# A change to a kernel

A Trainium2 kernel in raw Bass. Each change is traced through the code before it is run; then its result is given, and at the end why.

## The inputs

From the reference program:

~~~python
D_MODEL = 1024
BATCH = 1
SEQ = 256
DEPTH = 1
ATT_Q_HEADS = 8
ATT_KV_HEADS = 2
ATT_HEAD_DIM = 64
WINDOW = 128
ATT_BLOCK = 128
GLA_HEADS = 4
GLA_DK = 64
GLA_DV = 128
GLA_GATE_RANK = 16
GLA_GATE_NORMALIZER = 16.0
GLA_CHUNK = 64
N_EXPERTS = 32
TOP_K = 4
D_EXPERT = 1024
SWIGLU_LIMIT = 7.0
SWIGLU_ALPHA = 1.702
MOE_BLOCK = 128
NORM_EPS = 1e-6
ATT_WIDTH = ATT_Q_HEADS * ATT_HEAD_DIM
ATT_KV_WIDTH = ATT_KV_HEADS * ATT_HEAD_DIM
GLA_K_WIDTH = GLA_HEADS * GLA_DK
GLA_V_WIDTH = GLA_HEADS * GLA_DV
MIX_WIDTH = ATT_WIDTH + GLA_V_WIDTH
IN_SPLITS = (ATT_WIDTH, ATT_KV_WIDTH, ATT_KV_WIDTH, GLA_K_WIDTH, GLA_K_WIDTH, GLA_V_WIDTH, GLA_V_WIDTH, GLA_GATE_RANK)
IN_WIDTH = 2 * ATT_WIDTH + 2 * ATT_KV_WIDTH + 2 * GLA_K_WIDTH + 2 * GLA_V_WIDTH + GLA_GATE_RANK - ATT_WIDTH
HEAD_DIM = 64
NSA_HEADS = 4
NSA_W = NSA_HEADS * HEAD_DIM
NSA_CMP_LEN = 32
NSA_CMP_STRIDE = 16
NSA_CMP_HIDDEN = 256
NSA_SEL_BLOCK = 64
NSA_TOPN = 16
NSA_WINDOW = 512
MOBA_HEADS = 4
BIG = 1e9
def setup_inputs(seed=0):
    out = dict(first_inputs(seed))
    for name, value in second_inputs(seed + 1).items():
        if name != "x":
            out[name + "_2"] = value
    for name, value in third_inputs(seed + 2).items():
        if name != "x":
            out[name + "_3"] = value
    return out
def setup_inputs(seed=0):
    import zlib
    import numpy as np
    out = dict(_drawn_inputs(seed))
    spreads = {}
    factors = {'g_post_mix': 2.821,
     'g_post_ffn': 5.619,
     'sinks': 3.042,
     'b_mlp1': 4.62,
     'b_mlp2': 5.574,
     'c_3': 8.0,
     'w_ada_3': 8.0,
     'b_ada_3': 8.0,
     'norm1_3': 8.0,
     'norm2_3': 8.0,
     'w_in_3': 8.0,
     'w_ret_o_3': 8.0,
     'q_norm_3': 8.0,
     'kv_norm_3': 8.0,
     'w_uq_3': 8.0,
     'w_ukv_3': 8.0,
     'w_mla_o_3': 8.0,
     'w_out_3': 8.0,
     'w_grp_3': 8.0,
     'b_grp_3': 64.0,
     'w_exp_3': 8.0,
     'b_exp_3': 64.0,
     'w1_3': 8.0,
     'w3_3': 8.0,
     'w2_3': 8.0,
     'final_norm_3': 7.933}
    for name, (base, spread) in spreads.items():
        noise = np.random.default_rng([zlib.crc32(name.encode()), seed]).standard_normal(out[name].shape)
        drawn = base * np.exp(spread * noise) if base else spread * noise
        out[name] = __import__('jax').numpy.asarray(drawn.astype(out[name].dtype))
    for name, factor in factors.items():
        out[name] = (out[name] * factor).astype(out[name].dtype)
    return out
~~~

## The kernel

This version passes the check below. Parts that the changes do not touch are left out, as marked.

~~~python
from contextlib import ExitStack
import numpy as np
import concourse.bass as bass
from concourse import mybir
F32 = mybir.dt.float32
ALU = mybir.AluOpType
ACT = mybir.ActivationFunctionType
AX = mybir.AxisListType
P = 128
S = 256
NT = S // P
D = 1024
KT = D // P
# ... lines 14 to 18 left out
CONVW = 31
FF2 = 4096
SLOTS = 3
SLAB = 4096
BANK = 512
# ... lines 24 to 27 left out
PASSES = E1 + TOP1 * S // C1
# ... lines 29 to 38 left out
BLK, PART = 16, 4
NBLK, NPART = S // BLK, BLK // PART
# ... lines 41 to 52 left out
    first, end, first_slab, release, product, slab = {}, {}, {}, [], 0, 0
# ... lines 54 to 60 left out
        end[name] = product
# ... lines 62 to 82 left out
    before = np.broadcast_to((e[None, :] < e[:, None]).reshape(1, -1), (P, 1024))
# ... lines 84 to 110 left out
def build(nc, I, out, rel_scratch, dbg=None):
    first, end, first_slab, release = product_plan()
    landed = landed_plan()
    with ExitStack() as ctx:
        def sb(name, shape):
            return ctx.enter_context(nc.sbuf_tensor(name, shape, F32))
        def sem(name):
            return ctx.enter_context(nc.semaphore(name))
# ... lines 119 to 121 left out
        HTY = sb("HTY", [P, SLAB])
        HT = HTY[:, 0:KT * S].rearrange("p (k s) -> p k s", k=KT)
        Y = HTY[:, KT * S:].rearrange("p (a d) -> p a d", a=NT)
# ... lines 125 to 133 left out
        ident = sb("ident", [P, P])
# ... lines 135 to 147 left out
        scr = sb("scr", [P, 13312])
        ps = ctx.enter_context(nc.psum_tensor("ps", [P, 8, BANK], F32))
        def shaped(v, shape):
            names = "abcd"[:len(shape)]
            if len(shape) == 1:
                return v
            return v.rearrange(f"p ({' '.join(names)}) -> p {' '.join(names)}",
                               **{k: s for k, s in zip(names, shape)})
        def carve(base, *shape):
            n = int(np.prod(shape))
            assert base + n <= 13312, (base, shape)
            return shaped(scr[:, base:base + n], shape)
# ... lines 160 to 175 left out
        relv = Y[0:8, 1, 0:BANK]
        onehot = Y[0:33, 1, BANK:2 * BANK]
        slab_landed = [sem(f"slab_landed{i}") for i in range(SLOTS)]
        product_ready, product_free = sem("product_ready"), sem("product_free")
        consts_landed, first_landed = sem("consts_landed"), sem("first_landed")
        vec_landed = [sem(f"vec_landed{i}") for i in range(GVSLOTS)]
        vec_used = sem("vec_used")
        zeros_ready = sem("zeros_ready")
        rel_stored, rel_landed = sem("rel_stored"), sem("rel_landed")
        moe1_params_landed = sem("moe1_params_landed")
        block2_params_landed, tables_landed, before_landed = sem("block2_params"), sem("tables"), sem("before_landed")
        x_landed, stored = sem("x_landed"), sem("stored")
        dve_step, act_step = sem("dve_step"), sem("act_step")
        var_ready, std_ready = sem("var_ready"), sem("std_ready")
        cond_ready, h1_ready, abs_ready, glog_ready, loglog_ready = (sem(n) for n in (
            "cond_ready", "h1_ready", "abs_ready", "glog_ready", "loglog_ready"))
        mix_ready, h2_ready, route_shift, route_exp, gates_ready = (sem(n) for n in (
            "mix_ready", "h2_ready", "route_shift", "route_exp", "gates_ready"))
        m1 = {n: sem("m1_" + n) for n in (
# ... lines 195 to 197 left out
        m1_up = [sem(f"m1_up{b}") for b in range(2)]
        m1_landed = [sem(f"m1_landed{i}") for i in range(6)]
        m3 = {n: sem("m3_" + n) for n in (
# ... lines 201 to 208 stand in the diff
            "ret_scores", "ret_decayed", "ret_out", "ret_copied", "ret_ready", "mlarope_ready"))
        ret_gated, merge_ready, u2_ready, final_ready, mla_ready, convsilu_ready = (sem(n) for n in (
            "ret_gated", "merge_ready", "u2_ready", "final_ready", "mla_ready", "convsilu_ready"))
        att = {n: sem("att_" + n) for n in (
            "scores", "scores_read", "shift", "probs", "turned", "turned_copied", "out", "out_read", "sink")}
        lin = {n: sem("lin_" + n) for n in (
            "cum", "qdiff", "qexp", "queries", "kexp", "keys", "keys_used", "ddiff", "dexp", "sub", "diag", "diag_used", "tiles",
            "merged", "out", "read")}
        sS, sP, sPT = carve(6400, 4, S), carve(7424, 4, S), carve(8448, 2, 4, P)
        BIASR, BIASCR, flip = carve(6400, 8, S), carve(8448, NT, 4, NCMP), carve(8704, P)
        ada_bias, ada_quarters = scr[0:6 * D // P, 6144:6144 + P], carve(6272, P)
        Q1, AV = carve(0, 4, S), carve(1024, NT, P)
        GQ, GK = carve(1280, 2, S), carve(1792, 2, S)
        GVV, GG = carve(2304, NT, BANK), carve(3328, NT, BANK)
        GA, GZ, GL, CUM = carve(4352, S), carve(4608, 2, S), carve(5120, 2, S), carve(5632, 2, S)
        b1row = scr[:, 0:BANK]
        b2row = scr[0:E1, 2560:3584]
# ... lines 226 to 233 left out
        gatesT = scr[0:E1, 3776:4032]
# ... lines 235 to 239 left out
        cmp1, cmp2, before = carve(9664, 32, 32), carve(10688, 32, 32), carve(11776, 32, 32)
        SEL, PROD = carve(512, PASSES, E1), shaped(MOD[:, 0, 0:PASSES // 2 * E1], (PASSES // 2, E1))
        m1_slabs = [shaped(ring[:, j, :], (KT, BANK)) for j in range(3)] + [
            MOD[:, 1:5, :].rearrange("p m (h n) -> p (m h) n", h=2), shaped(HTY[:, :], (KT, BANK)), carve(9216, KT, BANK)]
# ... lines 244 to 250 stand in the diff
        KS = shaped(HTY[:, 0:1536], (3, 2, S))
        Q2, QM = carve(0, 2, S), carve(512, 2, S)
# ... lines 253 to 257 left out
        cmp_b1 = [scr[32 * (kv + 1):32 * (kv + 1) + 1, 13056:13312] for kv in range(2)]
        cw2, pww = carve(12288, 2, 2, 64), carve(12544, 2, S)
# ... lines 260 to 266 stand in the diff
        HG_KD, LQ2 = carve(0, 2, 2, S), carve(1024, 2, NBLK, BLK)
        HG_AT = carve(1824, 4, S), carve(3520, 4, P)
        FFT = carve(0, 32, S)
        RQ, RK = carve(0, 8, S), carve(2048, 8, S)
        RV, RG = carve(4096, NT, D), carve(6144, NT, D)
# ... lines 272 to 275 left out
        MG1, MG2 = carve(0, NT, D), MOD[:, 0:2, :]
        QNT, QPE, KNT, VV = carve(0, 8, S), carve(2048, 2, 4, S), carve(4096, 8, S), carve(9472, NT, D)
        YM = carve(0, NT, D)
# ... lines 279 to 283 left out
        PT3, GSUB, GJOB = scr[0:C, 1280:1536], carve(1536, SUBS, PG3), carve(1560, TURNS)
        GE3 = carve(1600, NT, (ROUNDS * G3 + 1) * PG3)
        zero_row = scr[0:1, 1824:2336]
        XG3, hT3 = carve(5120, KT, C), carve(5888, 2, 4 * C)
        sil3, aS3 = carve(6656, 2, F3), carve(7168, 2, F3)
        YS3, PICK3 = scr[0:C, 7680:8704], carve(8704, NT, 2 * C)
        m3_slabs = [shaped(v.rearrange("p k n -> p (k n)"), (2, KT, F3)) for v in m1_slabs[0:4]] + [
            shaped(v.rearrange("p k n -> p (k n)"), (4, D)) for v in m1_slabs[4:]]
# ... lines 292 to 304 left out
        n_window, n_nsa = 4, 8
        def bias_of(u, pair):
# ... lines 307 to 314 left out
            return m[:, k0:S].unsqueeze(1).to_broadcast([P, 2, nk])
# ... lines 316 to 331 left out
        lin_diag = ps[:, 7, S:S + 8 * PART].rearrange("p (t h i) -> p t h i", t=NT, h=4)
# ... lines 333 to 339 left out
        def _(sp):
# ... lines 341 to 347 left out
            def load(s, dst, src):
                sp.dma_start(dst, src).then_inc(slab_landed[s % SLOTS], 16)
            def column_slabs(w, bounds, view=kpn):
                for lo, hi in zip(bounds, bounds[1:]):
                    s = slab()
                    load(s, slot(s, KT, hi - lo), view(w[:, lo:hi]))
            with nc.allow_non_contiguous_dma("short vectors"):
                for dst, src in ((cvec[:, 0, :], I["c"][0].rearrange("(p k) -> p k", k=KT)),
                                 (cvec[:, 1, :], I["c_3"][0].rearrange("(p k) -> p k", k=KT)),
                                 (ada_bias, I["b_ada"][0].rearrange("(n c) -> n c", c=P)), (ident[:, :], I["c_ident"])):
                    sp.dma_start(dst, src).then_inc(first_landed, 16)
            sp.dma_start(X[:, :, :], I["x"][0].rearrange("(a p) n -> p a n", p=P)).then_inc(x_landed, 16)
            def ada_view(ap):
                return ap.rearrange("(p k) n -> p k n", k=KT)
            wide = list(range(0, 6 * D + 1, BANK))
# ... lines 363 to 403 left out
            for grp in range(2):
# ... lines 405 to 407 left out
                for half in range(2):
                    dst = shaped(ring[:, s % SLOTS, 2304:3072], (3, 4, 64))[:, :, :, 32 * half:32 * half + 32]
                    c = P + 32 * (1 - half)
                    for k in range(3):
                        load(s, dst[:, k], pe_cols[:, k, 4 * grp:4 * grp + 4, c:c + 32])
# ... lines 413 to 448 left out
        def _(pool):
            n = [0]
            def const(dst, src):
                n[0] += 1
                pool.dma_start(dst, src).then_inc(consts_landed, 16)
# ... lines 454 to 523 left out
            pool.wait_ge(m1["sum"], 1)
            pool.dma_start(cw2, I["nsa_cmp_w2_2"][0].rearrange("a (c p) n -> p a c n", p=P)).then_inc(block2_params_landed, 16)
            pool.dma_start(pww, kpn(I["conv_pw_w_2"][0])).then_inc(block2_params_landed, 16)
            pool.dma_start(convrow, I["conv_dw_w_2"][0]).then_inc(block2_params_landed, 16)
            for kv in range(2):
                pool.dma_start(cmp_b1[kv], I["nsa_cmp_b1_2"][0][kv:kv + 1, :]).then_inc(block2_params_landed, 16)
            pool.dma_start(ada_bias, I["b_ada_3"][0].rearrange("(n c) -> n c", c=P)).then_inc(block2_params_landed, 16)
            vector(6)
            vector(7)
            pool.wait_ge(mix_ready, 2)
            pool.dma_start(decay, I["c_decay"].rearrange("p (h s) -> p h s", h=4)).then_inc(tables_landed, 16)
            pool.dma_start(ropes, I["c_ropes"].rearrange("p (h s) -> p h s", h=4)).then_inc(tables_landed, 16)
# ... lines 536 to 540 left out
        def _(pe):
# ... lines 542 to 556 left out
            def turn(src, ready=None):
                for a in range(NT):
                    if ready is not None:
                        pe.wait_ge(ready, a + 1)
                    for half in range(2):
                        b = bank()
                        for k in range(4):
                            mm = pe.transpose(b[:, P * k:P * (k + 1)], src[:, a, P * (4 * half + k):P * (4 * half + k + 1)],
                                              ident[:, :])
# ... lines 566 to 585 left out
            def col(w, c, n=P):
                return lambda k: w[:, k, c:c + n]
            def twice(w, c):
                return col(w, c, 64), col(w, c, 64)
# ... lines 590 to 596 left out
            def modulation(name, j, i):
                at = i - (4 if name == "ada1b" else 0)
                s = first_slab[name] + at
                weights(s)
                w = slot(s, KT, BANK)
                b = bank()
                for k in range(KT):
                    for t in range(4):
                        pe.matmul(b[32 * t:32 * (t + 1), 0:P], csil[:, j, k:k + 1].to_broadcast([P, 32]), w[:, k, P * t:P * (t + 1)],
                                  start=k == 0, stop=False)
                n = ada_bias.shape[0]
                for t in range(4):
                    mm = pe.matmul(b[32 * t:32 * (t + 1), 0:P], ident[0:n, 4 * i + t:4 * i + t + 1].to_broadcast([n, 32]), ada_bias,
                                   start=False, stop=True)
                close(mm)
                pe.wait_ge(product_free, done[0])
                b = bank()
                for t in range(4):
                    mm = pe.matmul(b[:, P * t:P * (t + 1)], ident[:, 32 * t:32 * t + 1].to_broadcast([P, P]), ada_quarters,
                                   start=True, stop=True)
                close(mm)
            def queries_of(u, pair):
                kind, t, grp, _, _ = units[u]
                q = {"window": Q1[:, 2 * grp + pair, :] if kind == "window" else None, "cmp": Q2[:, pair, :],
# ... lines 621 to 642 left out
            def attend(u):
# ... lines 644 to 647 left out
                for kt in range(-(-nk // P)):
                    n = min(P, nk - P * kt)
                    for h in range(4):
                        mm = pe.transpose(ps[0:n, 6 + kt, P * h:P * (h + 1)], sP[:, h, P * kt:P * kt + n], ident[:, :])
# ... lines 652 to 662 left out
            def attention(u0, u1, between=lambda i: None):
                scores(u0)
                for u in range(u0, u1):
                    if u + 1 < u1:
                        scores(u + 1)
                    between(u - u0)
                    attend(u)
            def linear_attention(n, KDb, LDb, AT, v, dv):
                pe.wait_ge(att["out_read"], n_window + n_nsa * n)
                pe.wait_ge(lin["sub"], n + 1)
                for b in range(1, NPART):
                    for tile in range(NT):
                        for pair in range(2):
                            o = lin_off(b, tile)[:, 64 * pair:64 * (pair + 1)].rearrange("p (h t) -> p h t", h=2)
                            pe.matmul(o, KS[:, b - 1, pair, P * tile:P * (tile + 1)], QS[:, pair, b - 1, :, 32 * tile:32 * (tile + 1)],
                                      start=True, stop=True)
                pe.wait_ge(lin["diag"], n + 1)
                for tile in range(NT):
                    for pair in range(2):
                        for i in range(PART):
                            mm = pe.matmul(lin_diag[:, tile, 2 * pair:2 * pair + 2, i], LDb[:, pair, i, P * tile:P * (tile + 1)],
                                           heads2[:, :], start=True, stop=True)
                mm.then_inc(lin["diag_used"], 1)
                pe.wait_ge(lin["queries"], n + 1)
                for i in range(NBLK):
                    pe.wait_ge(lin["keys"], NBLK * n + i + 1)
                    for tile in range(1 if i < P // BLK else 2):
                        for pair in range(2):
                            if tile == 0:
                                o = ps[:, 4 + pair, :].rearrange("p (h t) -> p h t", h=2)[:, :, BLK * i:BLK * (i + 1)]
                            else:
                                o = ps[:, 6, :].rearrange("p (h t) -> p h t", h=4)[
                                    :, 2 * pair:2 * pair + 2, BLK * i - P:BLK * (i + 1) - P]
                            mm = pe.matmul(o, KDb[:, i % 2, pair, P * tile:P * (tile + 1)], QD[:, pair, i, :, :],
                                           start=True, stop=True)
                    mm.then_inc(lin["keys_used"], 1)
                pe.wait_ge(lin["merged"], n + 1)
                for a in range(NT):
                    for h in range(4):
                        for kt in range(a + 1):
                            w = AT[0][:, h, P * a:P * (a + 1)] if kt == 0 else AT[1][:, h, :]
                            mm = pe.matmul(ps[:, 4 + a, h * dv:(h + 1) * dv], w, v[:, kt, h * dv:(h + 1) * dv],
                                           start=kt == 0, stop=kt == a)
                mm.then_inc(lin["out"], 1)
# ... lines 707 to 868 left out
            pe.wait_ge(x1_ready, 1)
            pe.wait_ge(block2_params_landed, 96)
# ... lines 871 to 899 left out
            pe.wait_ge(blocks_ready, 1)
# ... lines 901 to 929 left out
            pe.wait_ge(conv_ready, 1)
# ... lines 931 to 1158 left out
        def _(act):
# ... lines 1160 to 1162 left out
            def step(ins):
                ins.then_inc(act_step, 1)
                steps[0] += 1
                act.wait_ge(act_step, steps[0])
            def product():
                g = done[0]
                act.wait_ge(product_ready, g + 1)
                done[0] += 1
                return ps[:, g % PBANKS, :]
            def read(dst, src, func=ACT.Copy, **kw):
                act.activation(dst, src, func, **kw).then_inc(product_free, 1)
# ... lines 1174 to 1184 left out
            def wide(dst, func=ACT.Copy):
                for i in range(2):
                    for a in range(NT):
                        b = product()
                        read(dst[:, a, BANK * i:BANK * (i + 1)], b, func)
            def diagonal(b, first_slot, n):
                v = b[:, 0:S * n].rearrange("p (c n) -> p c n", c=n)
                act.activation(BD[0:64, first_slot:first_slot + n, 0, :], v[0:64], ACT.Copy)
                read(BD[64:P, first_slot:first_slot + n, 1, :], v[64:P])
            def modulation(i):
                read(ada_quarters, product()[:, 0:P])
                read(MOD.rearrange("p m d -> p (m d)")[:, BANK * i:BANK * (i + 1)], product())
            def attention(u0, u1, between=lambda i: None):
                for u in range(u0, u1):
                    kind, t, grp, nk, _ = units[u]
                    st = att_stat[u % 2]
                    act.wait_ge(att["shift"], u + 1)
                    if u >= 1:
                        act.wait_ge(att["turned"], u)
                    if kind == "window":
                        act.activation(st["sink"], st["sink"], ACT.Exp)
                    for h in range(4):
                        ins = act.activation(sP[:, h, 0:nk], sS[:, h, 0:nk], ACT.Exp, bias=st["shift"][:, h:h + 1],
                                             accum_out=st["sum"][:, h:h + 1])
                    ins.then_inc(att["probs"], 1)
                    between(u - u0)
                    act.wait_ge(att["turned"], u + 1)
                    if u >= 1:
                        act.wait_ge(att["out"], u)
                    kts = -(-nk // P)
                    n = min(nk, P)
                    act.activation(sPT[0:n, 0:kts, :, :].rearrange("p k h q -> p k (h q)"), ps[0:n, 6:6 + kts, :], ACT.Copy)\
                        .then_inc(att["turned_copied"], 1)
            def within_blocks(n, LDb):
                act.wait_ge(lin["ddiff"], n + 1)
                act.activation(LQS, LQS, ACT.Exp)
                for b in range(1, NPART):
# ... lines 1222 to 1232 stand in the diff
                        act.wait_ge(lin["keys_used"], NBLK * n + i - 1)
                    for pair in range(2):
                        ins = act.activation(KDb[:, i % 2, pair, 0:BLK * i], cum[:, pair, 0:BLK * i], ACT.Exp,
                                             bias=cum[:, pair, BLK * i - 1:BLK * i], scale=-1.0)
                    ins.then_inc(lin["kexp"], 1)
                act.wait_ge(lin["out"], n + 1)
                for a in range(NT):
                    act.activation(dst[:, a, :], ps[:, 4 + a, 0:4 * dv], ACT.Copy).then_inc(lin["read"], 1)
            def log_sigmoid_part(dst, src):
                step(act.activation(dst, src, ACT.Abs))
                step(act.activation(dst, dst, ACT.Exp, scale=-1.0))
                act.activation(dst, dst, ACT.Ln, bias=1.0).then_inc(loglog_ready, 1)
            act.wait_ge(first_landed, 16 * n_first)
            act.activation(csil[:, :, :], cvec[:, :, :], ACT.Silu).then_inc(cond_ready, 1)
            root(2)
            for i in range(4):
                modulation(i)
            act.wait_ge(consts_landed, 16 * n_consts)
            b = product()
            read(relv, b[0:8, :])
            act.wait_ge(product_free, end["rel"])
            act.dma_start(rel_scratch, relv).then_inc(rel_stored, 16)
# ... lines 1255 to 1260 left out
            read(GQ[:, :, :], two(product()), scale=0.125)
# ... lines 1262 to 1271 left out
            log_sigmoid_part(GL[:, :, :], GZ[:, :, :])
            for i in range(4):
                read(BIAS[:, 2 * i:2 * i + 2, :], two(product()))
            read(BIASC[:, :, :, :].rearrange("p t h n -> p (t h n)"), product()[:, 0:NT * 4 * NCMP])
            def rest_of_modulation(i):
                modulation(4 + 2 * i)
                modulation(5 + 2 * i)
# ... lines 1279 to 1285 stand in the diff
            root(2)
            root(2)
# ... lines 1288 to 1305 left out
            def gate(n, b):
                act.wait_ge(m1["glu"], 2 * n + b + 1)
                act.activation(sig[:, b, :], glu[:, b, :], ACT.Sigmoid, scale=1.702).then_inc(m1["sig"], 1)
# ... lines 1309 to 1336 left out
            for a in range(NT):
                act.activation(Y[:, a, :].rearrange("p (c n) -> p c n", c=2), ps[:, 4 + 2 * a:6 + 2 * a, :], ACT.Copy)\
# ... lines 1339 to 1341 left out
            read(convw[:, :, 0:CONVW], two(product(), 32)[:, :, 0:CONVW])
# ... lines 1343 to 1348 left out
            act.activation(GN[:, :, :], b[:, :, 64:76], ACT.Sigmoid)
# ... lines 1350 to 1353 left out
            read(CA[:, :, CONVW - 1:], two(product()))
            read(CG[:, :, :], two(product()), ACT.Sigmoid)
            read(QH[:, :, :], two(product()))
# ... lines 1357 to 1362 stand in the diff
                read(CMID[64:64 + NCMP, kv, :], b[64:64 + NCMP, 0:P], ACT.Gelu_apprx_tanh)
            read(CHID[:, :, :, :], product()[:, 0:2 * P].rearrange("p (a c n) -> p a c n", a=2, c=2)[:, :, :, 0:NCMP])
            b = product()
            act.activation(KC[0:64, 0, :], b[0:64, 0:NCMP], ACT.Copy)
            read(KC[64:P, 1, :], b[64:P, 0:NCMP])
            read(VC[0:NCMP, :], product()[0:NCMP, 0:64])
# ... lines 1369 to 1385 stand in the diff
            root(2)
            turned()
# ... lines 1388 to 1405 left out
            for h in range(4):
                act.wait_ge(ret_out, h + 1)
                act.activation(Y[:, :, S * h:S * (h + 1)], two(ps[:, 6 + h % 2, :]), ACT.Copy).then_inc(ret_copied, 1)
            root(8)
            wide(MG1, ACT.Sigmoid)
            wide(MG2, ACT.Sigmoid)
# ... lines 1412 to 1425 left out
            attention(n_window + n_nsa, len(units))
# ... lines 1427 to 1481 left out
        def _(dve):
# ... lines 1483 to 1485 left out
            def step(ins):
                ins.then_inc(dve_step, 1)
                steps[0] += 1
                dve.wait_ge(dve_step, steps[0])
            def tell(ins, signal, value):
                ins.then_inc(signal, 1)
                dve.wait_ge(signal, value)
# ... lines 1493 to 1577 left out
            def finish(u):
# ... lines 1579 to 1592 left out
                dst = Y[:, t, at:at + 4 * width].rearrange("p (h d) -> p h d", h=4)
                add = kind in ("sel", "win")
                tell(dve.tensor_tensor(ONSA if add else dst, o, st["inv"].unsqueeze(2).to_broadcast([P, 4, width]), ALU.mult),
                     att["out_read"], u + 1)
                if add:
                    step(dve.tensor_tensor(dst, dst, ONSA, ALU.add))
            def attention(u0, u1, between=lambda i: None):
                shift(u0)
                for u in range(u0, u1):
                    if u + 1 < u1:
                        shift(u + 1)
                    between(u - u0)
                    finish(u)
            def within_blocks(n, q, k, cum, LDb):
                c5 = cum.rearrange("p c (b t j) -> p c b t j", t=NPART, j=PART)
                q4, k4 = (x.rearrange("p c (b i) -> p c b i", i=BLK) for x in (q, k))
                before_part = [KS[:, b - 1].rearrange("p c (b i) -> p c b i", i=BLK)[:, :, :, 0:PART * b] for b in range(1, NPART)]
                c4 = cum.rearrange("p c (b i) -> p c b i", i=BLK)
                shape = [P, PART, S // PART, PART]
                def later(x, pair):
                    return x[:, pair, :].rearrange("p (g i) -> p i g", i=PART).unsqueeze(3).to_broadcast(shape)
                def earlier(x, pair):
                    return x[:, pair, :].unsqueeze(1).to_broadcast([P, PART, S])
                ld4 = [LDb[:, pair].rearrange("p i (g s) -> p i g s", s=PART) for pair in range(2)]
                def parts_before():
                    for pair in range(2):
                        v = c5[:, pair].rearrange("p b t j -> p t b j")
                        step(dve.tensor_tensor(LQS[:, pair], v[:, 1:], v[:, 0:NPART - 1, :, PART - 1:].to_broadcast([P, 3, NBLK, PART]),
                                               ALU.subtract))
                    step(dve.memset(KS, 0.0))
                    for b in range(1, NPART):
                        step(dve.tensor_tensor(before_part[b - 1], c4[:, :, :, PART * b - 1:PART * b].to_broadcast([P, 2, NBLK, PART * b]),
                                               c4[:, :, :, 0:PART * b], ALU.subtract))
                def within_part():
                    for pair in range(2):
                        step(dve.tensor_tensor(ld4[pair], later(cum, pair), earlier(cum, pair).rearrange("p i (g s) -> p i g s", s=PART),
                                               ALU.subtract))
                    tell(dve.tensor_scalar(LDb, LDb, 0.0, None, ALU.min), lin["ddiff"], n + 1)
                def weigh_parts_before():
                    step(dve.memset(QS, 0.0))
                    dve.wait_ge(lin["dexp"], n + 1)
                    for h in range(2):
                        for pair in range(2):
                            rows_ = slice(64 * h, 64 * h + 64)
                            qs = QS[rows_, pair, :, h, :].rearrange("p t (b j) -> p t b j", j=PART)
                            qb = q4[rows_, pair].rearrange("p b (t j) -> p t b j", j=PART)[:, 1:]
                            step(dve.tensor_tensor(qs, qb, LQS[rows_, pair], ALU.mult))
                    for b in range(1, NPART):
                        ins = dve.tensor_tensor(before_part[b - 1], before_part[b - 1], k4[:, :, :, 0:PART * b], ALU.mult)
                        step(ins) if b < NPART - 1 else tell(ins, lin["sub"], n + 1)
                def weigh_within_part():
                    for pair in range(2):
                        step(dve.tensor_tensor(ld4[pair], ld4[pair], later(q, pair), ALU.mult))
# ... lines 1646 to 1652 stand in the diff
                    ins = dve.tensor_tensor(LQb[:, pair, 1:, :], c4[:, pair, 1:, :],
                                            c4[:, pair, 0:NBLK - 1, BLK - 1:BLK].to_broadcast([P, NBLK - 1, BLK]), ALU.subtract)
                    if pair == 0:
# ... lines 1656 to 1664 stand in the diff
                dve.wait_ge(lin["qexp"], n + 1)
                for h in range(2):
                    for pair in range(2):
                        rows_ = slice(64 * h, 64 * h + 64)
                        ins = dve.tensor_tensor(QD[rows_, pair, :, h, :], q4[rows_, pair, :, :], LQb[rows_, pair, :, :], ALU.mult)
# ... lines 1670 to 1673 left out
                for i in range(1, NBLK):
                    dve.wait_ge(lin["kexp"], (NBLK - 1) * n + i)
                    kd = KDb[:, i % 2, :, 0:BLK * i]
# ... lines 1677 to 1679 left out
                for tile in range(NT):
                    a = AT[tile][:, :, 0:P]
                    shape = [P, 4, P // PART, PART]
                    step(dve.tensor_tensor(a.rearrange("p h (g j) -> p h g j", j=PART), lin_diag[:, tile].unsqueeze(2).to_broadcast(shape),
                                           diag.rearrange("p (g j) -> p g j", j=PART).unsqueeze(1).to_broadcast(shape), ALU.mult))
                    a5 = a.rearrange("p h (b t j) -> p t h b j", t=NPART, j=PART)
                    for b in range(1, NPART):
                        step(dve.tensor_tensor(OFFS, lin_off(b, tile).rearrange("p (h b j) -> p h b j", h=4, j=PART),
                                               same[:, :].unsqueeze(1).unsqueeze(3).to_broadcast([P, 4, P // BLK, PART]), ALU.mult))
                        step(dve.tensor_tensor(a5[:, b], a5[:, b], OFFS, ALU.add))
                for pair in range(2):
                    o = ps[:, 4 + pair, :].rearrange("p (h t) -> p h t", h=2)
                    a = AT[0][:, 2 * pair:2 * pair + 2, :]
                    step(dve.tensor_tensor(a[:, :, 0:P], a[:, :, 0:P], o[:, :, 0:P], ALU.add))
                    step(dve.tensor_copy(a[:, :, P:S], o[:, :, P:S]))
                tell(dve.tensor_tensor(AT[1], AT[1], ps[:, 6, :].rearrange("p (h t) -> p h t", h=4), ALU.add),
                     lin["merged"], n + 1)
            def log_sigmoid_sums(n, z, part, cum, factor):
                dve.wait_ge(loglog_ready, n)
                for c in range(2):
                    ins = dve.scalar_tensor_tensor(part[:, c, :], z[:, c, :], 0.0, part[:, c, :], ALU.min, ALU.subtract)
                    if c == 0:
                        step(ins)
                tell(ins, log_ready, 1) if n == 2 else step(ins)
                if factor != 1.0:
                    step(dve.tensor_scalar(part, part, factor, None, ALU.mult))
                for c in range(2):
                    step(dve.tensor_tensor_scan(cum[:, c, :], ones[:, :], part[:, c, :], 0.0, ALU.mult, ALU.add))
# ... lines 1708 to 1712 left out
            def ranks(dst, v, groups, n, c1, c2, order):
                shape = [P, groups, n, n] if groups > 1 else [P, n, n]
                ax = 2 if groups > 1 else 1
                other, own = v.unsqueeze(ax).to_broadcast(shape), v.unsqueeze(ax + 1).to_broadcast(shape)
                o = order[:, 0:n, 0:n]
                if groups > 1:
                    o = o.unsqueeze(1).to_broadcast(shape)
# ... lines 1720 to 1723 left out
                step(dve.tensor_reduce(dst, c1, AX.X, ALU.add))
# ... lines 1725 to 1732 left out
            pieces = within_blocks(0, GQ[:, :, :], GK[:, :, :], CUM[:, :, :], GLA_LD)
# ... lines 1734 to 1794 left out
            shape = [P, PASSES // 2, E1]
            halves = [slice(0, PASSES // 2), slice(PASSES // 2, PASSES)]
            for half in halves:
                number = iota[:, half].unsqueeze(2).to_broadcast(shape)
                step(dve.tensor_tensor(SEL[:, half], number, ESTART.unsqueeze(1).to_broadcast(shape), ALU.is_ge))
                step(dve.tensor_tensor(PROD, number, through.unsqueeze(1).to_broadcast(shape), ALU.is_lt))
                step(dve.tensor_tensor(SEL[:, half], SEL[:, half], PROD, ALU.mult))
            def selected(dst, v):
                for half in halves:
                    step(dve.tensor_tensor(PROD, SEL[:, half], v.unsqueeze(1).to_broadcast(shape), ALU.mult))
                    step(dve.tensor_reduce(dst[:, half], PROD, AX.X, ALU.add))
# ... lines 1806 to 1840 left out
            add_gated_norm(Y, 5, m1["sum_read"], NT)
            dve.sem_inc(x1_ready, 1)
# ... lines 1843 to 1845 left out
            for kv in range(2):
                for r in range(2):
                    for jh in range(2):
                        hs = slice(64 * r, 64 * r + 64)
                        ins = dve.tensor_tensor(
                            BLOCKS[hs, kv, 8 * jh:8 * jh + 8, :], kct[hs, kv, :, jh:jh + NCMP, r],
                            cmp_pe[hs, kv, 8 * jh:8 * jh + 8].unsqueeze(2).to_broadcast([64, 8, NCMP]), ALU.add)
                        if kv + r + jh < 3:
# ... lines 1854 to 1862 stand in the diff
                    for c in range(2):
                        ins = dve.scalar_tensor_tensor(CACC[:, c, :], CA[:, c, k:k + S], convw[:, c, k:k + 1], CACC[:, c, :],
                                                       ALU.mult, ALU.add)
                        if k + c < CONVW:
                            step(ins)
# ... lines 1868 to 1873 stand in the diff
            inverse_roots(NT, 1e-5)
            for a in range(NT):
# ... lines 1876 to 1886 stand in the diff
            for a in range(NT):
                oa = o[:, a, :].rearrange("p (h d) -> p h d", h=4)
                step(dve.tensor_tensor(oa, oa, rstd[:, 4 * a:4 * a + 4].unsqueeze(2).to_broadcast([P, 4, 64]), ALU.mult))
# ... lines 1890 to 1902 left out
            for i, r in enumerate((RQ, RK)):
                dve.wait_ge(product_free, end["u1T"] + 4 * (i + 1))
                x1, x2 = r[:, 0:8:2, :], r[:, 1:8:2, :]
                cos, sin = (ropes[:, i, :].unsqueeze(1).to_broadcast([P, 4, S]) for i in range(2))
# ... lines 1907 to 1912 left out
                step(ins) if r is RQ else tell(ins, rope_ready, 1)
# ... lines 1914 to 1935 left out
            for a in range(NT):
                for h in range(4):
                    moments(Y[:, a, S * h:S * (h + 1)], 4 * a + h)
            inverse_roots(8, 1e-6)
            for a in range(NT):
                for h in range(4):
                    yh = Y[:, a, S * h:S * (h + 1)]
                    center_scale(yh, yh, 4 * a + h)
            tell(dve.tensor_tensor(Y[:, :, :], Y[:, :, :], RG[:, :, :], ALU.mult), ret_ready, 1)
# ... lines 1945 to 1947 left out
            for j in range(2):
                step(dve.tensor_tensor(QPE[:, j, :, :], QPE[:, j, :, :],
                                       ropes[:, 2 + j, :].unsqueeze(1).to_broadcast([P, 4, S]), ALU.mult))
            tell(dve.tensor_tensor(QPE[:, 0, :, :], QPE[:, 0, :, :], QPE[:, 1, :, :], ALU.add), mlarope_ready, 1)
            attention(n_window + n_nsa, len(units))
# ... lines 1953 to 2073 left out
~~~

## The check

Each version is built for the chip and then run in the instruction-level simulator with its race detector on. The run must end, and the outputs must be finite and agree with the reference within bounds. A version can fail by a data race, a semaphore race, a deadlock, NaN or inf, wrong values, a read of memory that it has not written, or a refusal by the build. The simulator fills memory that was never written with NaN and refuses most reads of bytes that still belong to an earlier tile. The race detector takes semaphore waits and drains, with what follows from them, as order. Queue order serves between TensorE's matmuls and transposes, except in the row-tile case below; on another engine it does not order a compute instruction's write after an earlier compute instruction's read, whatever the distance. It also counts as data races, when nothing orders them, two engines on one PSUM bank and 32-partition quadrant, reads included; two matmuls from different row tiles of one tiling mode into one bank and quadrant; and two Pool instructions in which different Q7 cores both read or both write the same 16 partitions, the cores being counted from each operand's start partition. A wait on an engine's compute instruction covers its earlier compute instructions. Most reads of SBUF or PSUM bytes last written under another tensor's name are refused, padding included.

## Change 1, to the kernel above

~~~diff
--- before.py
+++ after.py
@@ -201,8 +201,8 @@
             "rounds", "pick", "pick_back", "gather", "gather_read", "gates", "up", "sil", "hidden", "turn", "turn_read",
             "used", "down_read", "back", "back_read", "scatter", "sum", "sum_read", "zero", "step")}
         m3_landed = [sem(f"m3_landed{i}") for i in range(6)]
-        x1_ready, blocks_ready, conv_ready, convln_ready, keep_ready, log_ready = (sem(n) for n in (
-            "x1_ready", "blocks_ready", "conv_ready", "convln_ready", "keep_ready", "log_ready"))
+        x1_ready, blocks_ready, conv_gated, conv_ready, convln_ready, keep_ready, log_ready = (sem(n) for n in (
+            "x1_ready", "blocks_ready", "conv_gated", "conv_ready", "convln_ready", "keep_ready", "log_ready"))
         y2_ready, relu_ready, x2_ready, u1_ready, cq_ready, rope_ready = (sem(n) for n in (
             "y2_ready", "relu_ready", "x2_ready", "u1_ready", "cq_ready", "rope_ready"))
         ret_scores, ret_decayed, ret_out, ret_copied, ret_ready, mlarope_ready = (sem(n) for n in (
@@ -244,7 +244,7 @@
         GLA_KD = carve(10496, 2, 2, S)
         LQ = carve(6400, 2, NBLK, BLK)
         GLA_AT = carve(12032, 4, S), carve(4608, 4, P)
-        GLA_LD, HG_LD = carve(10496, 2, PART, S), carve(5120, 2, PART, S)
+        GLA_LD, HG_LD = carve(10496, 2, PART, S), carve(5376, 2, PART, S)
         flat_h = H.rearrange("p a d -> p (a d)")
         QS, LQS = shaped(flat_h[:, 0:768], (2, 3, 2, NBLK * PART)), shaped(flat_h[:, 768:1152], (2, 3, NBLK, PART))
         OFFS = shaped(flat_h[:, 1152:1280], (4, P // BLK, PART))
@@ -260,7 +260,7 @@
         convrow = scr[0:CONVW, 13056:13312]
         convw = carve(2944, 2, 32)
         CA, CG, CACC = carve(3520, 2, CONVW - 1 + S), carve(4096, 2, S), carve(4608, 2, S)
-        CTOK, CSIL = carve(5120, NT, S), carve(5632, 2, S)
+        CTOK, CSIL = carve(3520, NT, S), carve(4608, 2, S)
         QH, FH, IH, GH = carve(9472, 2, S), carve(9984, 2, S), carve(10496, NT, S), carve(11008, NT, S)
         HCUM, HLOG = carve(11520, 2, S), carve(4096, 2, S)
         ONSA = carve(12032, 4, 64)
@@ -1222,11 +1222,9 @@
                     kb = KS[:, b - 1].rearrange("p c (b i) -> p c b i", i=BLK)[:, :, :, 0:PART * b]
                     act.activation(kb, kb, ACT.Exp)
                 act.activation(LDb, LDb, ACT.Exp).then_inc(lin["dexp"], 1)
-            def linear_attention(n, cum, LQb, KDb, LDb, dst, dv):
+            def linear_attention(n, cum, LQb, KDb, dst, dv):
                 act.wait_ge(lin["qdiff"], n + 1)
                 act.activation(LQb, LQb, ACT.Exp).then_inc(lin["qexp"], 1)
-                if LDb is not None:
-                    within_blocks(n, LDb)
                 act.wait_ge(lin["queries"], n + 1)
                 for i in range(1, NBLK):
                     if i >= 2:
@@ -1279,7 +1277,7 @@
                 if i == 1:
                     within_blocks(0, GLA_LD)
             attention(0, n_window, rest_of_modulation)
-            linear_attention(0, CUM, LQ[:, :, :, :], GLA_KD, None, Y[:, :, BANK:], P)
+            linear_attention(0, CUM, LQ[:, :, :, :], GLA_KD, Y[:, :, BANK:], P)
             root(8)
             turned()
             wide(H)
@@ -1357,6 +1355,11 @@
             read(FH[:, :, :], two(product()))
             read(IH[:, :, :], two(product()))
             read(GH[:, :, :], two(product()), ACT.Sigmoid)
+            act.wait_ge(conv_gated, 1)
+            act.wait_ge(product_free, end["in2"])
+            log_sigmoid_part(HLOG[:, :, :], FH[:, :, :])
+            act.wait_ge(log_ready, 1)
+            act.activation(FH[:, :, :], FH[:, :, :], ACT.Sigmoid, scale=-1.0).then_inc(keep_ready, 1)
             for kv in range(2):
                 b = product()
                 act.activation(CMID[0:NCMP, kv, :], b[0:NCMP, 0:P], ACT.Gelu_apprx_tanh)
@@ -1369,17 +1372,15 @@
             attention(n_window, n_window + n_nsa, modulation)
             for i in range(n_nsa, 12):
                 modulation(i)
+                if i == 10:
+                    within_blocks(1, HG_LD)
             read(CTOK[:, :, :], two(product()))
             root(2)
             act.wait_ge(convln_ready, 1)
             act.activation(CTOK[:, :, :], CTOK[:, :, :], ACT.Silu).then_inc(convsilu_ready, 1)
             read(CSIL[:, :, :], two(product()))
             read(Y[:, :, 512:768], two(product()))
-            act.wait_ge(product_free, end["pw2"])
-            log_sigmoid_part(HLOG[:, :, :], FH[:, :, :])
-            act.wait_ge(log_ready, 1)
-            act.activation(FH[:, :, :], FH[:, :, :], ACT.Sigmoid, scale=-1.0).then_inc(keep_ready, 1)
-            linear_attention(1, HCUM, LQ2[:, :, :, :], HG_KD, HG_LD, Y[:, :, 768:], 64)
+            linear_attention(1, HCUM, LQ2[:, :, :, :], HG_KD, Y[:, :, 768:], 64)
             root(8)
             turned()
             wide(H)
@@ -1646,7 +1647,7 @@
                         ins = dve.tensor_tensor(LDb[:, pair], LDb[:, pair], earlier(k, pair), ALU.mult)
                         step(ins) if pair == 0 else tell(ins, lin["diag"], n + 1)
                 return parts_before, within_part, weigh_parts_before, weigh_within_part
-            def linear_attention(n, q, k, cum, LQb, KDb, AT, pieces=()):
+            def linear_attention(n, q, k, cum, LQb, KDb, AT):
                 c4 = cum.rearrange("p c (b i) -> p c b i", i=BLK)
                 step(dve.tensor_copy(LQb[:, :, 0, :], c4[:, :, 0, :]))
                 for pair in range(2):
@@ -1656,9 +1657,7 @@
                         step(ins)
                 tell(ins, lin["qdiff"], n + 1)
                 q4 = q.rearrange("p c (b i) -> p c b i", i=BLK)
-                for piece in pieces:
-                    piece()
-                if not pieces:
+                if n == 0:
                     dve.wait_ge(lin["diag_used"], n + 1)
                 for i in range(2):
                     step(dve.memset(KDb[:, i, :, :], 0.0))
@@ -1854,9 +1853,10 @@
                             step(ins)
             tell(ins, blocks_ready, 1)
             step(dve.memset(CA[:, :, 0:CONVW - 1], 0.0))
-            step(dve.tensor_tensor(CA[:, :, CONVW - 1:], CA[:, :, CONVW - 1:], CG[:, :, :], ALU.mult))
+            tell(dve.tensor_tensor(CA[:, :, CONVW - 1:], CA[:, :, CONVW - 1:], CG[:, :, :], ALU.mult), conv_gated, 1)
             for c in range(2):
                 step(dve.tensor_scalar(CACC[:, c, :], CA[:, c, 0:S], convw[:, c, 0:1], conv_bias[:, c:c + 1], ALU.mult, ALU.add))
+            log_sigmoid_sums(2, FH, HLOG[:, :, :], HCUM, 1.0)
             def taps(i):
                 each = -(-(CONVW - 1) // n_nsa)
                 for k in range(1 + each * i, min(CONVW, 1 + each * (i + 1))):
@@ -1868,6 +1868,10 @@
                         else:
                             tell(ins, conv_ready, 1)
             attention(n_window, n_window + n_nsa, taps)
+            parts_before, within_part, weigh_parts_before, weigh_within_part = within_blocks(
+                1, QH[:, :, :], FH[:, :, :], HCUM[:, :, :], HG_LD)
+            parts_before()
+            within_part()
             dve.wait_ge(product_free, end["convT"])
             for a in range(NT):
                 moments(CTOK[:, a, :], a)
@@ -1876,11 +1880,10 @@
                 center_scale(CTOK[:, a, :], CTOK[:, a, :], a)
             step(dve.tensor_tensor(CTOK[:, :, :], CTOK[:, :, :], both(conv_g), ALU.mult))
             tell(dve.tensor_tensor(CTOK[:, :, :], CTOK[:, :, :], both(conv_b), ALU.add), convln_ready, 1)
-            log_sigmoid_sums(2, FH, HLOG[:, :, :], HCUM, 1.0)
             dve.wait_ge(keep_ready, 1)
-            dve.wait_ge(product_free, end["pw2"])
-            pieces = within_blocks(1, QH[:, :, :], FH[:, :, :], HCUM[:, :, :], HG_LD)
-            linear_attention(1, QH[:, :, :], FH[:, :, :], HCUM[:, :, :], LQ2, HG_KD, HG_AT, pieces)
+            weigh_parts_before()
+            weigh_within_part()
+            linear_attention(1, QH[:, :, :], FH[:, :, :], HCUM[:, :, :], LQ2, HG_KD, HG_AT)
             dve.wait_ge(lin["read"], 4)
             o = Y[:, :, 768:]
             head_rms(o, 64)
~~~

### Trace

1. Hunks in order.
 - Semaphores: `conv_gated` is added.
 - Carves: `HG_LD` moves from 5120 to 5376. `CTOK` moves from 5120 to 3520, and `CSIL` from 5632 to 4608.
 - ACT `linear_attention`: it loses its `LDb` argument and the inner `within_blocks` call. The n = 0 call is adapted.
 - ACT block 2: the log-sigmoid of `FH` and its sigmoid move up to just after `GH`, behind `conv_gated` and `end["in2"]`.
 - ACT tail: `within_blocks(1, HG_LD)` is called after `modulation(10)`, and the old log-sigmoid lines with the `end["pw2"]` wait go.
 - DVE `linear_attention`: `pieces` goes, and the `diag_used` wait is now for n = 0 only.
 - DVE block 2: the gating multiply signals `conv_gated`, and `log_sigmoid_sums` moves before the attention.
 - DVE after attention: `parts_before` and `within_part` run at once. The two weighing pieces run after `keep_ready`, and the `end["pw2"]` wait goes.

2. `conv_gated`: the one increment is `tell(dve.tensor_tensor(CA..., CG...), conv_gated, 1)`. The waits are ACT's `act.wait_ge(conv_gated, 1)` and the `tell`'s own. Could this form a cycle? ACT waits after it has read `CA`, `CG`, `QH`, `FH`, `IH` and `GH`, so the multiply's inputs are already delivered. DVE's earlier `blocks_ready` step depends on products before that point. DVE then waits for `loglog_ready` 2, which ACT raises after `conv_gated`. ACT next waits for `log_ready`, which DVE raises inside `log_sigmoid_sums`. The chain runs forward only. The plan that defines `end["in2"]` is left out, so that count cannot be checked here.

3. `HLOG` = `carve(4096, 2, S)` has the same words as `CG` (4096 to 4608). Does ACT's Abs into `HLOG` overtake DVE's read of `CG`? The multiply is the last printed reader of `CG`, and `conv_gated` is on that instruction, so ACT's write is ordered after it. `FH` is rewritten only after `log_ready`, which is on the second `scalar_tensor_tensor`, the last reader of raw `FH`. Both close.

4. `CTOK` now covers 3520 to 4032, inside `CA` (3520 to 4092). ACT fills `CTOK` from a product of transposed `CACC`, and PE has `pe.wait_ge(conv_ready, 1)`, raised by the last tap. All reads of `CA` precede that. `CSIL` covers 4608 to 5120, exactly `CACC`. ACT writes it from the transpose of `CTOK`, whose own product needed `CACC` to have been read. `HG_AT[1]` (3520 to 4032) now lies on `CTOK`. It is written by DVE after the `lin["kexp"]` waits, and ACT raises those after `read(Y[:, :, 512:768], ...)`, so PE has finished with `CTOK`. These moves hold.

5. The `diag_used` wait before the memset of `KDb`: it serves n = 0, where `GLA_KD` and `GLA_LD` share base 10496. `HG_KD` is 0 to 1024 and `HG_LD` is 5376 to 7424, so the memset of `KDb` touches nothing that PE's diagonal matmuls read. For n = 1 the old form, with `pieces`, also took no wait there.

6. The new `HG_LD` is 2·4·256 = 2048 words, 5376 to 7424. In words: pair 0 is 5376 to 6400 and pair 1 is 6400 to 7424. Among the printed neighbours are:
 - `sS` = 6400 to 7424, all of pair 1;
 - `sP` from 7424, not touched;
 - `ada_bias` = `scr[0:48, 6144:6272]`, inside pair 0 on partitions 0 to 47;
 - `ada_quarters` = `carve(6272, P)`, 6272 to 6400, inside pair 0 on all partitions.

 `CTOK` and `CSIL` no longer overlap it.

7. `sS` against DVE's early write: could ACT still be reading scores of unit 11? DVE's `finish(11)` reads the attention output. PE makes that output from `sPT`, which ACT copies after the Exp of `sS`. The wait inside `finish` is in left-out lines, but the output it reads depends on that Exp. No fault is shown here.

8. `ada_bias` and `ada_quarters`: are they still in use when `within_part` runs? Pool reloads `ada_bias` with `b_ada_3`, the last of six loads counted by `block2_params_landed` 96. ACT's `attention(n_window, n_window + n_nsa, modulation)` covers modulations 0 to 7, one per unit 4 to 11. Then `for i in range(n_nsa, 12): modulation(i)` does 8, 9, 10 and 11. Each one starts with `read(ada_quarters, product()[:, 0:P])` on ACT. PE's `modulation` reads `ada_bias` as moving operand to build that first product, and reads `ada_quarters` for the second.

9. The DVE side, in issue order, is `attention(...)`, `parts_before()`, `within_part()`, then `dve.wait_ge(product_free, end["convT"])`. `within_part` writes `ld4[0]`, words 5376 to 6400, by `step(dve.tensor_tensor(ld4[pair], later(cum, pair), ...))`, and then clamps all of `LDb` in place. Between `finish(11)` and these writes, the printed waits are DVE's own `step` waits. The wait on `end["convT"]` comes after them. `finish(11)` follows PE's output for unit 11. ACT's `modulation(8)` comes after ACT's last `turned_copied`, and nothing makes DVE wait for it.

10. So DVE's write of words 6272 to 6400 has no order with ACT's write of `ada_quarters` in `modulation(8)`, nor with PE's read of it. Likewise DVE's write of 6144 to 6272 has no order with PE's read of `ada_bias` for modulations 8 to 11. Could the old order have covered this? The old code also had `HG_LD` across these words (5120 to 7168), but it ran the pieces after `dve.wait_ge(product_free, end["pw2"])`. ACT takes pw2's product after all twelve modulations, so that wait protected both buffers. The diff removes it and puts nothing in its place before `within_part`.

11. A second case, on ACT itself: `if i == 10: within_blocks(1, HG_LD)` waits for `ddiff` 2 and exponentiates `LDb`. ACT then goes on to `modulation(11)`, whose first read writes `ada_quarters`. That is offset 6272 − 5376 = 896, so pair 0, i = 3, s from 128 to 255. These decay weights are replaced by modulation quarters before DVE's `weigh_within_part` uses them. PE's bias for modulation 11 may also come from Exp values. This holds whatever the timing, since ACT issues in that order, so the values would be wrong even where the engines happened to interleave kindly.

12. Remaining places: `lin["ddiff"]`, `dexp`, `sub` and `diag` each still rise once per n, so their counts agree. `weigh_within_part` reads `FH` after `keep_ready`, which still follows the sigmoid. `QS`, `LQS` and `KS` sit in `H` and `HTY`. Their other block 2 users are partly in left-out lines and are not judged. No cycle appears: `ddiff` does not depend on modulation 11.

13. Weighing: the overlap at 6144 to 6400 is certain from printed addresses, and the missing order between DVE's `within_part` and the ACT and PE work of modulations 8 to 11 holds on every schedule. The Trainium skill's overview page calls unsynchronised concurrent access to the same memory a real hazard, and says the engines run in parallel unless a semaphore links them. The race detector should report this before the corrupted outputs can be compared, so wrong values rank second. The forecast is a data race on `HG_LD` against `ada_bias` and `ada_quarters`.

Verdict before the run: it fails with a data race (chance of passing: 4 in 100).

### Result

The version failed with a data race.

~~~text
RaceCondition: Single-core race (core 0)
WRITE(scr) without proper synchronization with prior op READ(scr) which is PE instruction #4191, but this WRITE is only synchronized with PE instructions through #4155.
Prior Instruction I-2810 :  PE Matmult out=[dt.float32@ps_set+393216:[[4096, 32], [1, 128]]] in=[dt.float32@scr_set+6144:[[13312, 48], [1, 128]], dt.float32@ident_set+35:[[128, 48], [0, 32]]] start_tensor_calc=False stop_tensor_calc=True tile_size=(64, 32) tile_position=(0, 96)  update:S[product_ready]++1
Current Instruction I-7611 : DVE TensorTensor wait:S[dve_step]>=330 out=[dt.float32@scr_set+5376:[[13312, 128], [1, 1024]]] in=[dt.float32@scr_set+11520:[[13312, 128], [1, 4], [4, 64], [0, 4]], dt.float32@scr_set+11520:[[13312, 128], [0, 4], [1, 256]]] op=AluOpType.subtract  update:S[dve_step]++1
~~~

## Trying a fix

Steps 9 and 10 found it: I-7611 writes `ld4[0]`, words 5376 to 6399; I-2810 reads `ada_bias` at 6144 on 48 partitions. Its `ident` offset 35 = 4·8 + 3 is modulation 8, t = 3. A base of 6400 clears `ada_bias`, `ada_quarters` and step 11's overwrite.

~~~diff
--- before.py
+++ after.py
@@ -245,5 +245,5 @@
         LQ = carve(6400, 2, NBLK, BLK)
         GLA_AT = carve(12032, 4, S), carve(4608, 4, P)
-        GLA_LD, HG_LD = carve(10496, 2, PART, S), carve(5376, 2, PART, S)
+        GLA_LD, HG_LD = carve(10496, 2, PART, S), carve(6400, 2, PART, S)
         flat_h = H.rearrange("p a d -> p (a d)")
         QS, LQS = shaped(flat_h[:, 0:768], (2, 3, 2, NBLK * PART)), shaped(flat_h[:, 768:1152], (2, 3, NBLK, PART))
~~~

`HG_LD` becomes words 6400 to 8448, exactly `sS` and `sP`. Unit 11's output in `finish(11)` depends on the Exp of `sS` and the transposes of `sP`, so both buffers are likely free before `within_part`, and modulations 8 to 11 keep theirs. The early pieces stay where the change put them. The risks are a left-out view on words 7424 to 8448 and a later race from the dropped `end["pw2"]` wait that the first one hid. Chance of passing: 83 in 100.

The patched version passed the check.

The run confirms the move: the race is gone and nothing that it hid stops the version (not run on a chip). The patch cures the fault by taking `HG_LD` off words still in use. It adds no wait and keeps every early piece. It relies on `sS`, as the failing version already did, and now also on `sP` being finished with after unit 11; the wait in `finish` is left out, so that stays a likely reading, which the race detector did not contradict.

## Why change 1 failed

A write needs order after every earlier read of the same words on another engine; the rule is the message's. In the passing kernel `HG_LD` also lay over `ada_bias` and `ada_quarters`, but its pieces ran after the waits for `end["convT"]` and `end["pw2"]`, products that ACT takes after modulation 11.

A chip would be harmed: the Trainium skill's overview calls unsynchronised access to the same memory a real hazard, and ACT's `modulation(11)` writes over exponentiated `LDb` in program order (not run).

The trace in hindsight. The forecast was right. Steps 8 to 10 decided it. Step 13 overstates in one detail: ACT's work of modulation 11 is ordered after `within_part`, by the `lin["ddiff"]` wait that step 11 names, so on ACT the order is missing only for modulations 8 to 10. Step 10 credits the `end["pw2"]` wait; the kept `end["convT"]` wait also came before the old pieces, and the hoist passes that too. Step 11's second fault recounts: 896 = 3·256 + 128, so i = 3, s 128 to 255; the patched version lacks it, since its `HG_LD` starts at 6400, where `ada_quarters` ends. Steps 2, 7 and 12 leaned partly on left-out lines. The patched version keeps that code and passes in the simulator; step 7's argument for `sS` still has to hold, and now a like one for `sP`.

To carry over. When a write into carved scratch is hoisted above a semaphore wait, list every buffer whose words overlap it and check that the reads and writes which the passed wait covered are ordered by something else. Where they are not, keep a wait or place the write on words that are free by then.
